# A change to a kernel

A Trainium2 kernel in raw Bass. Each change is traced through the code before it is run; then its result is given, and at the end why.

## The inputs

From the reference program:

~~~python
D_MODEL = 2048
BATCH = 1
SEQ = 256
DEPTH = 1
D_CONV = D_MODEL // 2
CONV_WIDTH = 3
N_HEADS = 16
N_KV_HEADS = 4
HEAD_DIM = 64
D_ATTN = N_HEADS * HEAD_DIM
D_KV = N_KV_HEADS * HEAD_DIM
WINDOW = 128
BLOCK = 128
ROPE_THETA = 10000.0
N_BRANCH = 2
D_FF = 5632
EPS = 1e-6
SPLIT_SIZES = (D_CONV, D_CONV, D_CONV, D_ATTN, D_KV, D_KV, D_MODEL, D_MODEL)
SPLIT_POINTS = tuple(int(p) for p in np.cumsum(SPLIT_SIZES)[:-1])
D_IN_PROJ = int(sum(SPLIT_SIZES))
D_MIX = D_MODEL
CONV_CH = D_MIX // 2
N_Q_HEADS = (D_MIX - CONV_CH) // HEAD_DIM
N_KV_HEADS_2 = 2
GQA_GROUP = N_Q_HEADS // N_KV_HEADS_2
ATTN_CH = N_Q_HEADS * HEAD_DIM
KV_CH = N_KV_HEADS_2 * HEAD_DIM
IN_COLS = 2 * CONV_CH + ATTN_CH + 2 * KV_CH
CONV_K = 31
ROT_DIM = HEAD_DIM // 4
ROPE_THETA_2 = 500000.0
N_KEYS = 128
N_EXPERTS = N_KEYS * N_KEYS
PEER_HEADS = 8
PEER_KEY_DIM = 256
PEER_HALF = PEER_KEY_DIM // 2
PEER_TOPK = 16
PEER_CHUNK = 128
_drawn_inputs = setup_inputs
def setup_inputs(seed=0):
    out = dict(first_inputs(seed))
    for name, value in second_inputs(seed + 1).items():
        if name != "x":
            out[name + "_2"] = value
    return out
def setup_inputs(seed=0):
    import zlib
    import numpy as np
    out = dict(_drawn_inputs(seed))
    spreads = {}
    factors = {'b_gate': 4.656,
     'sink_logits': 8.0,
     'norm1_g_2': 2.89,
     'conv_ln_g_2': 13.504,
     'conv_ln_b_2': 13.058,
     'q_norm_g_2': 7.602,
     'k_norm_g_2': 8.0,
     'attn_sinks_2': 164.902,
     'conv_dw_b_2': 6.001,
     'norm2_g_2': 5.788}
    for name, (base, spread) in spreads.items():
        noise = np.random.default_rng([zlib.crc32(name.encode()), seed]).standard_normal(out[name].shape)
        drawn = base * np.exp(spread * noise) if base else spread * noise
        out[name] = __import__('jax').numpy.asarray(drawn.astype(out[name].dtype))
    for name, factor in factors.items():
        out[name] = (out[name] * factor).astype(out[name].dtype)
    return out
~~~

## The kernel

This version passes the check below. Parts that the changes do not touch are left out, as marked.

~~~python
from contextlib import ExitStack
import numpy as np
import concourse.bass as bass
from concourse import mybir
F32 = mybir.dt.float32
F32R = mybir.dt.float32r
BF16 = mybir.dt.bfloat16
I32 = mybir.dt.int32
U32 = mybir.dt.uint32
ALU = mybir.AluOpType
ACT = mybir.ActivationFunctionType
AX = mybir.AxisListType
D = 2048
S = 256
# ... lines 15 to 18 left out
CONSTS = {}
PARAMS = {}
def _columns(table, sizes):
    at = 0
    for name, n in sizes:
        table[name] = (at, n)
        at += n
    return at
# ... lines 27 to 30 left out
def constants():
    c = np.zeros((128, N_CONST), np.float32)
    def put(name, a):
        at, n = CONSTS[name]
        c[:, at:at + n] = np.asarray(a, np.float32).reshape(128, n)
# ... lines 36 to 80 left out
def _program(nc, a, out, ctx):
    def sem(name):
        return ctx.enter_context(nc.semaphore(name))
    PE, DV, AC, PO, SP = [Engine(sem("s_" + n)) for n in ("pe", "dve", "act", "pool", "sp")]
    base = [16640]
    def at(name, shape, dt=F32, offset=None):
# ... lines 87 to 93 left out
    CONST = at("CONST", [128, N_CONST])
    PAR = at("PAR", [128, N_PARAM])
    SINK = at("SINK", [128, 2, 16])
    QKG = at("QKG", [128, 2, 64])
    SM = at("SM", [128, 256])
    ROT = at("ROT", [128, 12, 16])
    POSI = at("POSI", [128, 2], I32)
    RES = at("RES", [128, 2, D])
    UN = at("UN", [128, 2, D])
    gb_at = base[0]
    GB = at("GB", [128, D])
    RAW = at("RAW", [128, NRAW, 1024])
    HI = at("HI", [128, NHI, 1024], F32R)
    LO = at("LO", [128, NHI, 1024], F32R)
    XX = at("XX", [128, 16, 2, S], F32R)
    XH, XL = XX[:, :, 0, :], XX[:, :, 1, :]
    STAGE = at("STAGE", [128, 16, S], offset=base[0])
    FH = at("FH", [128, 16, S], F32R)
    UF = at("UF", [128, 16, S], offset=base[0])
    FL = at("FL", [128, 16, S], F32R)
    arena = base[0]
    def over(name, shape, where, dt=F32):
        return at(name, shape, dt, offset=arena + where)
# ... lines 117 to 150 left out
    OH2 = at("OH2", [128, 2, 4, 128, 2], BF16, offset=gb_at)
    TG = at("TG", [128, 128, 3, 2], BF16, offset=gb_at + 4 * K)
    TR = at("TR", [128, 2, S], offset=gb_at + 6 * K)
    mask1_at = const_at + 4 * CONSTS["mask1"][0]
    BP = at("BP", [128, 2, S], offset=const_at + 4 * CONSTS["mask2"][0])
    TAB = at("TAB", [128, 2, S], BF16, offset=mask1_at)
    KEYS2 = at("KEYS2", [128, 128, 2], BF16, offset=mask1_at + K)
# ... lines 158 to 240 left out
    background = []
    beside = []
# ... lines 243 to 252 left out
    def step():
        advance(evacuations)
        advance(beside)
        owed[0] += rate[0]
        while owed[0] >= 1:
            owed[0] -= 1
            advance(background)
    def pause(n):
        for _ in range(n):
            yield
# ... lines 263 to 274 left out
    def flush():
        settle()
        while background or beside:
            advance(background)
            advance(beside)
# ... lines 280 to 364 left out
    def spare_two():
        t_next[0] += t_next[0] % 2
        (i, _, fr), (i2, _, fr2) = spare(), spare()
        assert i % 2 == 0 and i2 == i + 1
        return i, PS[:, 2048 + 512 * i:3072 + 512 * i], [fr, fr2]
# ... lines 370 to 388 left out
    def scale_of_both(m, box):
        ss, v, y1, y2, y = (SM[:, 232 + at:232 + at + n] for at, n in ((0, 4), (4, 2), (6, 2), (8, 2), (10, 2)))
# ... lines 391 to 411 left out
    def normed(scale_and_mark, gb, m_g, free, m_id=None):
# ... lines 413 to 418 left out
        for q in range(4):
# ... lines 420 to 422 left out
            for t in range(2):
                i, b, fr = spare()
# ... lines 425 to 429 left out
                m = PE.do(fn, m_un[q, t], fr, m_id or m_const)
# ... lines 431 to 439 left out
    def turned(g, gb, m_in, m_g, free, marks, m_un, m_un_read):
# ... lines 441 to 446 left out
        for t in range(2):
            i, b, fr = spare()
# ... lines 449 to 453 left out
            m = PE.do(fn, m_u[t], fr)
# ... lines 455 to 460 left out
    def spread(y, m_y, diag, r, *free):
        md = [AC.do(lambda e, t=t: e.activation(diag[:, t, :], ident, ACT.Copy, scale=y[:, t:t + 1]), m_y, *free)
              for t in range(2)]
        i, b, fr = spare()
# ... lines 465 to 469 left out
        m = PE.do(fn, md, fr)
# ... lines 471 to 478 left out
    def attention(nkv, q_tok, k_tok, v_tok, qt_, kt_, sc, pt, mask, sink, at0, m_in, res_box, seen):
        per = 8 // nkv
        m_q, m_k = [], []
        for t in range(2):
            for g in range(2):
                i, b, fr = spare()
# ... lines 485 to 489 left out
                m = PE.do(fn, fr, m_in)
# ... lines 491 to 495 left out
            i, b, fr = spare()
# ... lines 497 to 500 left out
            m_turn = PE.do(fn, fr, m_in)
# ... lines 502 to 507 left out
        stats = [[SM[:, at + 16 * j:at + 16 * j + 16] for j in range(5)] for at in (32, 112)]
# ... lines 509 to 513 left out
        def score(qt, g):
# ... lines 515 to 517 left out
            for r in range(2):
                i, b, fr = spare()
# ... lines 520 to 527 left out
                m = PE.do(fn, fr, m_q, m_k)
# ... lines 529 to 556 left out
        def turn_over(qt, g):
            got = []
            for kb in range(seen[qt]):
                i, b, fr = spare()
# ... lines 561 to 564 left out
                turned[g] = m = PE.do(fn, fr, m_div[g])
# ... lines 566 to 573 left out
        def values(qt, half):
            i, b, fr = spare()
# ... lines 576 to 585 left out
            pt_read[half] = m = PE.do(fn, fr, m_t[2 * half], m_t[2 * half + 1])
            h, l = (z[:, at0 + 4 * half:at0 + 4 * half + 4, 128 * qt:128 * qt + 128] for z in (FH, FL))
            t_free[i] = sp = split(h, l, b.rearrange("p (k s) -> p k s", k=4), m, res_box.get("dst_free"))
# ... lines 589 to 635 left out
        before = m_rope[-1] if m_rope else None
# ... lines 637 to 655 left out
        m_rope.append(DV.do(lambda e, t=t: e.tensor_copy(k_tok[:, t, :, 64:128], k_tok[:, t, :, 0:64]), w))
# ... lines 657 to 661 left out
    background.append(attention(4, q_tok, k_tok, V1, QT, KT, sc1, pt1, const("mask1"), SINK[:, 0, :], 0,
# ... lines 663 to 782 left out
    beside.append(scale_spread())
# ... lines 784 to 819 left out
        yield
        m = DV.do(lambda e: e.tensor_scalar(rot[2], rot[0], float(np.pi / 2), None, ALU.add), m)
        m = DV.do(lambda e: e.tensor_scalar(rot[3], rot[2], float(np.pi), None, ALU.is_gt), m)
        m = DV.do(lambda e: e.scalar_tensor_tensor(out=rot[2], in0=rot[3], scalar=-TWO_PI, in1=rot[2],
                                                   op0=ALU.mult, op1=ALU.add), m)
        yield
        PI_ = 3.1415925
        m1 = DV.do(lambda e: e.tensor_scalar(rot[0], rot[0], PI_, -PI_, ALU.min, ALU.max), m)
        m2 = DV.do(lambda e: e.tensor_scalar(rot[2], rot[2], PI_, -PI_, ALU.min, ALU.max), m)
        m_sin = AC.do(lambda e: e.activation(rot[4], rot[0], ACT.Sin), m1)
        m_cos = AC.do(lambda e: e.activation(rot[5], rot[2], ACT.Sin), m2)
    background.append(rotations())
    ff_free = [mix_ready, mix_ready]
    zf_free = [mix_ready, mix_ready]
    sum_free[id(BF)] = [mix_ready, m_sq]
    m_down = m_mix_read
    n_ff = 0
    for n, th in enumerate(thirds):
        act_ready = []
        for q in th:
            av, gv = AV[n_ff % 2], GV[n_ff % 2]
            silu = []
            def first(m, av=av, silu=silu):
                silu.append(AC.do(lambda e: e.activation(av[:], av[:], ACT.Silu), m))
            def second(m, av=av, gv=gv, silu=silu, j=4 * (q - th[0]), i=n_ff % 2, act_ready=act_ready, m_down=m_down):
                m = DV.do(lambda e: e.tensor_tensor(gv[:], gv[:], av[:], ALU.mult), m, silu[0])
                ff_free[i] = split(FH[:, j:j + 4, :], FL[:, j:j + 4, :], gv[:], m, m_down)
                act_ready.append(ff_free[i])
            for i, (dst, c0, then) in enumerate(((av, 4 * q, first), (gv, 44 + 4 * q, second))):
                z, marks = ZF[i], []
                ms = [product_both(x_ready, z[:, 2 * b:2 * b + 2, :], BF, lambda i=i: zf_free[i]) for b in range(2)]
                zf_free[i] = marks
                evacuations.append(centred(dst, z, c0, ms, ff_free[n_ff % 2], marks, then))
            n_ff += 1
        if n == 2:
            m_res_read, m_x_read = m_un, mm_done[-1]
            x_marks, m_un, m_un_read = [None] * 4, [], []
        for g in range(4):
            pair, banks, m = product(True, 4 * len(th), FH, FL, lambda k: act_ready[k // 4])
            if n == 2:
                acc_free[pair] = residual_both(banks, m, g, m_res_read)
            else:
                acc_free[pair] = residual(banks, m, g, False, m_un)
        if n == 0:
            m_gb1 = DV.do(lambda e: e.tensor_tensor(GB1[:], GB1[:], GB[:], ALU.mult), m_gb, m_gb1)
        m_down = mm_done[-1]
    late.clear()
    advance(evacuations)
    late_ready = lambda k: x_marks[k // 4]
    box, m_res, arena_free = {}, [], [m_un, ff_free, m_junk]
    R2, RD2 = STAGE[:, 8, :], STAGE[:, 9, :].rearrange("p (t s) -> p t s", t=2)
    m_r2 = []
    def scales():
        yield
        yield
        yield from scale_of_both(m_ssq[0], box)
        m_r2.append(spread(*box["both"], RD2, R2, m_down))
        yield
        y1, m_y1 = box["first"]
        for q in range(4):
            for t in range(2):
                m_res.append(scaled(RES, y1, GB, q, t, m_y1, m_gb, m_un))
            yield
    beside.append(scales())
    BI = UF[:].rearrange("p c s -> p (c s)")[:, 0:1280]
    m_bi = PO.dma(lambda e: e.dma_start(BI, rows(a["b_qkv_2"])), l_bi, m_down)
    CV = GB[:].rearrange("p (c s) -> p c s", c=8)
    m_pad = []
    m_cv = [None] * 8
    def causal(cs, m_h, taps):
        n = 0
        for c in cs:
            m_cv[c] = DV.do(lambda e, c=c: e.tensor_scalar(CV[:, c, :], HP[:, c, 0:S], par("cw2", 31 * c),
                                                           par("cb2", c), ALU.mult, ALU.add), m_h, m_pad, m_res)
        yield
        for k in range(1, 31):
            for c in cs:
                m_cv[c] = DV.do(lambda e, c=c, k=k: e.scalar_tensor_tensor(
                    out=CV[:, c, :], in0=HP[:, c, k:k + S], scalar=par("cw2", 31 * c + k), in1=CV[:, c, :],
                    op0=ALU.mult, op1=ALU.add), m_cv[c])
# ... lines 900 to 911 stand in the diff
        for k in ks:
            diagonal(c, k)
            if k % 2:
                yield
    def causal_pe(cs, m_h):
        for c in cs:
# ... lines 918 to 930 stand in the diff
                                                                           ALU.add), m, m_res)
            held.discard(i)
            yield
    def conv_input(p, m_h):
        pair, banks, m = product(False, 16, XH, XL, late_ready)
        if p == 0:
            m_pad.append(DV.do(lambda e: e.memset(HP[:, :, 0:30], 0.0), arena_free))
        r = R2.unsqueeze(1).to_broadcast([128, 2, S])
        sg, hp = (SG[:, (2 * p) % 4:(2 * p) % 4 + 2, :], HP[:, 2 * p:2 * p + 2, 30:286])
        m_g = DV.do(lambda e: e.tensor_tensor(sg, two(banks[1]), r, ALU.mult), m, m_h, m_r2, arena_free)
        m_v = DV.do(lambda e: e.tensor_tensor(hp, two(banks[0]), r, ALU.mult), m)
        acc_free[pair] = [m_g, m_v]
        box2["dst_free"].append(m_v)
        m_sg = [AC.do(lambda e, c=c: e.activation(sg[:, c, :], sg[:, c, :], ACT.Sigmoid,
                                                  bias=par("b2", 8 + 2 * p + c)), m_g) for c in range(2)]
        return [DV.do(lambda e, c=c: e.scalar_tensor_tensor(
            out=hp[:, c, :], in0=hp[:, c, :], scalar=par("b2", 2 * p + c), in1=sg[:, c, :], op0=ALU.add,
            op1=ALU.mult), m_v, m_sg[c]) for c in range(2)]
    box2 = {"dst_free": [m_down]}
    m_h = conv_input(0, None)
# ... lines 951 to 957 stand in the diff
        pair, banks, m = product(True, 16, XH, XL, late_ready, width=w)
        free = []
        for t in range(2):
            d = Z2[:, t, 512 * g:512 * g + w]
            y, m_y = box["both"]
            r = DV.do(lambda e, d=d, g=g, w=w, t=t, y=y, b=banks[t]: e.scalar_tensor_tensor(
                out=d, in0=b[:, 0:w], scalar=y[:, t:t + 1], in1=BI[:, 512 * g:512 * g + w], op0=ALU.mult,
                op1=ALU.add), m, m_y, m_bi, arena_free)
            free.append(r)
# ... lines 967 to 973 stand in the diff
        sq = un[:, 2048 * t:2048 * t + 1152]
        ss, v, y = (SM[:, 112 + 20 * (3 * t + i):112 + 20 * (3 * t + i) + 18] for i in range(3))
        m = AC.do(lambda e: e.activation(sq, Z2[:, t, 0:1152], ACT.Square), z_done[t], m_un_read)
        m_qk.append(AC.do(lambda e: e.activation(V2[:, t, :], Z2[:, t, 1152:1280], ACT.Copy), z_done[t]))
        yield
        m = DV.do(lambda e: e.tensor_reduce(ss, sq.rearrange("p (h d) -> p h d", d=64), AX.X, ALU.add), m)
        yield
        m = rstd(ss, 1.0 / 64, v, y, m)
        yield
        m = DV.do(lambda e: e.tensor_tensor(z, z, y.unsqueeze(2).to_broadcast([128, 18, 64]), ALU.mult), m)
        yield
        m = [DV.do(lambda e, i=i, lo=lo, n=n: e.tensor_tensor(
            z[:, lo:lo + n, :], z[:, lo:lo + n, :], QKG[:, i, :].unsqueeze(1).to_broadcast([128, n, 64]), ALU.mult),
            m, m_small) for i, lo, n in ((0, 0, 16), (1, 16, 2))]
        yield
        r1, r2 = z[:, :, 0:8], z[:, :, 8:16]
        c, s = (w[:, t, :].unsqueeze(1).to_broadcast([128, 18, 8]) for w in (cos2, sin2))
        w4 = [un[:, 2048 * t + 1200 + 144 * i:2048 * t + 1344 + 144 * i].rearrange("p (h d) -> p h d", d=8)
              for i in range(4)]
        ms = [DV.do(lambda e, o=o, r=r, f=f: e.tensor_tensor(o, r, f, ALU.mult), m, m_sin, m_cos)
              for o, r, f in ((w4[0], r1, c), (w4[1], r2, s), (w4[2], r2, c), (w4[3], r1, s))]
        yield
        m1 = DV.do(lambda e: e.tensor_tensor(r1, w4[0], w4[1], ALU.subtract), ms)
        m2 = DV.do(lambda e: e.tensor_tensor(r2, w4[2], w4[3], ALU.add), ms)
        kz = Z2[:, t, 1024:1152].rearrange("p (k d) -> p k d", k=2)
        m3 = [DV.do(lambda e, j=j: e.tensor_copy(KD2[:, t, :, 64 * j:64 * j + 64], kz), m1, m2) for j in range(2)]
        m_qk.extend([m1, m2, m3])
        yield
# ... lines 1002 to 1015 stand in the diff
        advance(on_pe)
    while beside:
        advance(beside)
    box1["pt_read"] = box2["sc_free"]
    un_free.append(box2["sc_free"])
    rate[0] = 1
    conv_ready = []
    def layer_normed():
        nonlocal m_gb, m_keys
        i, b, fr = spare()
        held.add(i)
        mu = b[:, 0:S]
        HV = HP[:].rearrange("p c s -> p (c s)")[:, 0:2048].rearrange("p (c s) -> p c s", c=8)
        def summed(o, src, c, m):
            return PE.do(lambda e: e.matmul(o, const("mean"), src[:, c, :], start=c == 0, stop=c == 7,
                                            skip_group_check=True), m)
        for c in range(8):
            m = summed(mu, CV, c, [fr, m_cv[c]])
            if c == 3:
                yield
        yield
        i2, b, fr = spare()
        held.add(i2)
        var = b[:, 0:S]
        quarters, m_sq = [], []
        for q in range(4):
            c2 = slice(2 * q, 2 * q + 2)
            quarters.append(DV.do(lambda e, c2=c2: e.tensor_tensor(
                CV[:, c2, :], CV[:, c2, :], mu.unsqueeze(1).to_broadcast([128, 2, S]), ALU.subtract), m))
            m_sq.append(AC.do(lambda e, c2=c2: e.activation(HV[:, c2, :], CV[:, c2, :], ACT.Square), quarters[q],
                              m_cv))
            if q % 2:
                yield
        t_free[i] = quarters
        held.discard(i)
        for q in range(4):
            for c in (2 * q, 2 * q + 1):
                m = summed(var, HV, c, [fr, m_sq[q]])
            if q == 1:
                yield
        yield
        vv, yy = SG[:, 0, :], SG[:, 1, :]
        t_free[i2] = m = DV.do(lambda e: e.tensor_copy(SG[:, 2, :], var), m)
        held.discard(i2)
        m_yy = rstd(SG[:, 2, :], 1.0, vv, yy, m)
        yield
        for half in range(2):
            c4 = slice(4 * half, 4 * half + 4)
            m = DV.do(lambda e, c4=c4: e.tensor_tensor(CV[:, c4, :], CV[:, c4, :], yy.unsqueeze(1).to_broadcast(
                [128, 4, S]), ALU.mult), m_yy)
            ms = [AC.do(lambda e, c=c: e.activation(HV[:, c, :], CV[:, c, :], ACT.Silu, bias=par("lnb", c),
                                                    scale=par("lng", c)), m)
                  for c in range(4 * half, 4 * half + 4)]
            yield
            conv_ready.append(split(FH[:, 4 * half:4 * half + 4, :], FL[:, 4 * half:4 * half + 4, :],
                                    HV[:, 4 * half:4 * half + 4, :], ms, m_down, dg_read, m_bi_read))
            yield
        m_gb = PO.dma(lambda e: e.dma_start(GB[:], rows(a["norms"][4])), l_gb2, ms)
        m_keys = PO.dma(lambda e: e.dma_start(KEYT[:], a["keys"]), l_keys, box2["pt_read"], ms)
    m_keys = None
    background.append(layer_normed())
    for g in range(4):
        pair, banks, m = product(True, 8, FH, FL, lambda k: [box2[0], box2[1]], k0=8)
        acc_free[pair] = residual(banks, m, g, False, m_res)
    flush()
    for g in range(4):
        pair, banks, m = product(True, 8, FH, FL, lambda k: conv_ready[k // 4])
        acc_free[pair] = residual(banks, m, g, True, m_res)
    x_ready, m_un, m_un_read = normed(scale_of(4, m_ssq[0]), GB, m_gb, m_x_read)
    NEG = -3.0e38
    chosen = [None, None]
    def best(v, idx, s, m):
        m = DV.do(lambda e: e.max(v[:, 0:8], s), m)
        ma = DV.do(lambda e: e.max_index(idx[:, 0:8], v[:, 0:8], s), m)
        m = DV.do(lambda e: e.match_replace(s, v[:, 0:8], s, NEG), m, ma)
        m = DV.do(lambda e: e.max(v[:, 8:16], s), m)
        return DV.do(lambda e: e.max_index(idx[:, 8:16], v[:, 8:16], s), m, ma)
    last_choice = [None]
    def choose(t, g):
        T = TK[:, t, :]
# ... lines 1096 to 1100 left out
        which, sm = W[:, 288:304].bitcast(BF16), W[:, 352:354]
# ... lines 1102 to 1104 left out
        before = last_choice[0]
# ... lines 1106 to 1153 left out
    def against_keys(g, qh, m_qh):
        for t in range(2):
            i, b, fr = spare()
# ... lines 1157 to 1161 left out
            m = PE.do(fn, fr, m_qh, m_keys)
            qh_free[g % 2] = m
            d = SUB[:, t, 4 * g:4 * g + 4, :]
            t_free[i] = AC.do(lambda e, b=b, d=d: e.activation(d, b.rearrange("p (k s) -> p k s", k=4), ACT.Copy), m,
                              conv_ready, box2["pt_read"], box2[1])
# ... lines 1167 to 1170 left out
    for g in range(4):
        pair, banks, m = product(False, 16, XH, XL, x_ready)
        qh = QH[g % 2]
        acc_free[pair] = m_qh = [AC.do(lambda e, i=i, qh=qh, b=banks[i]: e.activation(
            qh[:, 2 * i:2 * i + 2, :], two(b), ACT.Copy), m, qh_free[g % 2], box2["pt_read"], conv_ready)
            for i in range(2)]
        evacuations.append(against_keys(g, qh, m_qh))
        background.extend(choose(t, g) for t in range(2))
    m_tab = []
    def tables():
        turned = []
        for t in range(2):
            i, b, fr = spare()
# ... lines 1184 to 1187 left out
            turned.append((i, b, PE.do(fn, fr, chosen)))
# ... lines 1189 to 1213 left out
    def gates(r, spread):
        marks = []
        built = [None, None]
        def build(blk):
            k, ts, qs = blk % 2, slice(8 * blk, 8 * blk + 8), slice(4 * blk, 4 * blk + 4)
            def pairs(i, n):
                return TAB[:, i, ts].rearrange("p (q j) -> p q j", j=2).unsqueeze(2).to_broadcast([128, 4, n, 2])
            m_oh = DV.do(lambda e: e.tensor_tensor(
                OH2[:, k], KEYS2[:].unsqueeze(1).to_broadcast([128, 4, 128, 2]), pairs(1, 128), ALU.is_equal),
                m_tab, oh_read[k])
            m = DV.do(lambda e: e.tensor_tensor(
                EQ[:, k], KEYS2[:, 32 * r:32 * r + 32, :].unsqueeze(1).to_broadcast([128, 4, 32, 2]), pairs(0, 32),
                ALU.is_equal), m_tab, oh_read[k])
            built[k] = [m_oh, DV.do(lambda e: e.tensor_tensor(
                GOH[:, k], EQ[:, k].unsqueeze(2).to_broadcast([128, 4, 3, 32, 2]),
                TG[:, qs].unsqueeze(3).to_broadcast([128, 4, 3, 32, 2]), ALU.mult), m)]
        def accumulated(k, b, fr):
# ... lines 1231 to 1237 left out
            return PE.do(fn, built[k], fr)
        def side_by_side(k, b, fr):
# ... lines 1240 to 1245 left out
            return PE.do(fn, built[k], fr)
        apart = r > 1
        build(0)
        yield
        for blk in range(32):
            k = blk % 2
            if blk < 31:
                build(blk + 1)
            for _ in range(spread if blk % 4 else max(spread - 1, 1)):
                yield
            if apart:
                i, b, fr = spare_two()
                m_pe = oh_read[k] = side_by_side(k, b, fr)
# ... lines 1259 to 1266 left out
            if k == 0:
                i, b, fr = spare()
            m_pe = oh_read[k] = accumulated(k, b, fr if k == 0 else None)
# ... lines 1270 to 1314 left out
    def first_gates():
        nonlocal hb_free
        gm_read[1] = list(chosen)
        yield from pause(3)
# ... lines 1319 to 1324 left out
    def first_blocks():
        nonlocal hb_free
        for j in range(4):
# ... lines 1328 to 1331 left out
            m_moved[j] = AC.do(lambda e, j=j: e.activation(blocks(GM[0], j), blocks(UF, j), ACT.Copy), m_first[j],
                               staged[2][j])
            yield
            hb_free = weighted(1, j, [staged[1][j], hb_free], blocks(STAGE, j), HB[:], [m_moved[j]] * 8)
# ... lines 1336 to 1339 left out
    background.extend([first_gates(), first_blocks()])
    up_staged(GM[2], staged[0], m_keys_read)
    up_staged(STAGE[:], staged[1], None)
    up_staged(UF[:], staged[2], None)
# ... lines 1344 to 1360 left out
    background.extend([gates(1, 1), multiply_third()])
# ... lines 1362 to 1364 left out
    for c in range(2, 8):
        if c > 2:
            up(c, free, ready[c])
        if c in (2, 4):
            background.append(gates(c // 2 + 1, 3))
# ... lines 1370 to 1440 left out
~~~

## The check

Each version is built for the chip and then run in the instruction-level simulator with its race detector on. The run must end, and the outputs must be finite and agree with the reference within bounds. A version can fail by a data race, a semaphore race, a deadlock, NaN or inf, wrong values, a read of memory that it has not written, or a refusal by the build. The simulator fills memory that was never written with NaN and refuses most reads of bytes that still belong to an earlier tile.

## Change 1, to the kernel above

~~~diff
--- before.py
+++ after.py
@@ -900,12 +900,14 @@
                 n += 1
                 if n % taps == 0:
                     yield
-    DG = [z[:].rearrange("p c s -> p (c s)")[:, 0:2048].rearrange("p (i j) -> p i j", j=128) for z in (STAGE, UF)]
-    dg_read = [m_down] * 32
+    flat = STAGE[:].rearrange("p c s -> p (c s)")
+    DG = [flat[:, at:at + 128] for at in [*range(0, 2048, 128), *range(3072, 4096, 128)]]
+    dg_read = [m_down] * len(DG)
     diagonals = []
     def diagonal(c, k):
-        n = len(diagonals) % 32
-        d = DG[n // 16][:, n % 16, :]
+        n = len(diagonals)
+        n = n if n < 24 else (n - 24) % 16
+        d = DG[n]
         diagonals.append((d, n, AC.do(lambda e: e.activation(d, ident, ACT.Copy, scale=par("cw2", 31 * c + k)),
                                       dg_read[n])))
     def build(c, ks):
@@ -918,13 +920,15 @@
             i, b, fr = spare()
             held.add(i)
             for k in range(31):
-                at = 31 * (c - cs[0]) + k
+                at = 31 * cs.index(c) + k
                 if at >= 8 and len(diagonals) < 31 * len(cs):
                     diagonal(cs[len(diagonals) // 31], len(diagonals) % 31)
                 d, n, m = diagonals[at]
                 dg_read[n] = m = PE.do(lambda e, c=c, k=k, d=d, b=b: e.matmul(
                     b[:, 0:S], d, HP[:, c, k:k + S], start=k == 0, stop=k == 30, skip_group_check=True),
-                    m, m_h, m_pad, fr if k == 0 else None)
+                    m, m_h[c // 7], m_pad, fr if k == 0 else None)
+                if n >= 16:
+                    box2["dst_free"].append(m)
                 if k % 4 == 3:
                     yield
             m_cv[c] = t_free[i] = DV.do(lambda e, c=c, b=b: e.tensor_scalar(CV[:, c, :], b[:, 0:S], par("cb2", c), None,
@@ -951,7 +955,7 @@
     beside.append(causal([0, 1], m_h, 3))
     m_h = conv_input(1, m_h)
     beside.append(causal([2, 3], m_h, 3))
-    background.append(build(6, range(16)))
+    background.append(build(4, range(24)))
     z_done = [[], []]
     for g in range(3):
         w = 512 if g < 2 else 256
@@ -967,7 +971,6 @@
             z_done[t].append(r)
         acc_free[pair] = free
     m_bi_read = free
-    dg_read[16:] = [m_bi_read] * 16
     m_qk = []
     def heads_normed(t):
         z = Z2[:, t, 0:1152].rearrange("p (h d) -> p h d", d=64)
@@ -1002,14 +1005,15 @@
     box2["sc_free"] = m_qk
     sc2 = UN[:].rearrange("p t (h k) -> p (t h) k", k=256)
     beside.insert(0, together(heads_normed(0), heads_normed(1)))
-    background.append(build(6, range(16, 31)))
+    background.append(pause(8))
     background.append(attention(2, Z2[:, :, 0:1024], KD2, V2, QT2, KT2, sc2, PT2, const("mask2"), SINK[:, 1, :], 8,
                                 m_qk, box2, (1, 2)))
     m_h = conv_input(2, m_h)
-    beside.append(causal([4, 5], m_h, 4))
+    m_h4 = m_h
     m_h = conv_input(3, m_h)
     m_x_read = mm_done[-1]
-    on_pe = [causal_pe((6, 7), m_h)]
+    beside.append(causal([5, 6], [m_h4, m_h], 4))
+    on_pe = [causal_pe((4, 7), [m_h4, m_h])]
     rate[0] = 2
     while on_pe or 1 not in box2:
         step()
~~~

### Trace

1. The hunks in order.
- Hunk 1: `DG` was 16 slots of 128 floats in `STAGE` plus 16 in `UF`. It becomes 24 slots, all in `STAGE`: floats 0 to 2047 (slots 0–15) and 3072 to 4095 (slots 16–23). The slot number was `len % 32`; it is now `n` below 24 and `(n - 24) % 16` after.
- Hunk 2: `causal_pe` uses `cs.index(c)` and `m_h[c // 7]`, and appends reads of slots 16–23 to `box2["dst_free"]`.
- Hunk 3: `build(6, range(16))` becomes `build(4, range(24))`.
- Hunk 4: `dg_read[16:] = [m_bi_read] * 16` goes.
- Hunk 5: the second build becomes `pause(8)`; channels 5 and 6 go to `causal` on DVE, 4 and 7 to `causal_pe`.

2. Placement. `STAGE` is made at `offset=base[0]` and `FH` follows at the same base, so `STAGE` shares bytes with `FH`: 16 chunks of 256 floats. Slots 0–15 are chunks 0–7 and slots 16–23 are chunks 12–15. `R2` is chunk 8 and `RD2` chunk 9, floats 2048 to 2559. Do the new slots touch them? The second range starts at 3072, so they do not. `BI` lies in `UF`, floats 0 to 1279, and no slot is there now. The removed `m_bi_read` assignment protected only slots over `UF`, so its removal closes. The layer norm's split still names `m_bi_read` itself.

3. First use of each slot. `dg_read = [m_down] * len(DG)` has 24 entries. `m_down` is the last down-product matmul mark, the last reader of `FH` chunks. The ACT copy of `ident` waits for it. All operands are the same kinds as before, SBUF F32 in and out, so they stay legal.

4. Channel indices. `conv_input(p)` returns marks for channels 2p and 2p+1. `m_h4` covers 4 and 5, `m_h` covers 6 and 7. In `causal_pe`, 4 // 7 = 0 picks `m_h4`, 7 // 7 = 1 picks `m_h`. `cs.index(4)` = 0 and `cs.index(7)` = 1, so `at` runs 0–30 and then 31–61. `causal([5, 6], [m_h4, m_h], 4)` waits for both. A nested wait list is already used in `arena_free`, which holds `ff_free`. Channels 0–3, 5, 6 on DVE and 4, 7 on PE fill all eight entries of `m_cv`. This closes.

5. Which diagonals exist when `causal_pe` starts? `build(4, range(24))` appends indices 0 to 23, for taps 0–23 of channel 4, in slots 0 to 23. How far `background` has been advanced depends on lines left out; taking the build as finished, `len(diagonals)` is 24.

6. The loop by hand, first trips. For `at` 0 to 7 no diagonal is made. At `at` = 0 the matmul reads slot 0 and sets `dg_read[0]`; likewise slots 1–7. At `at` = 8, `if at >= 8 and len(diagonals) < 31 * len(cs)` holds with 24 < 62. `diagonal(cs[24 // 31], 24)` makes index 24, channel 4 tap 24, in slot (24 - 24) % 16 = 0. Its ACT write waits for `dg_read[0]`, the matmul of `at` = 0. Safe. At `at` = 9, index 25 goes to slot 1 after matmul 1. In general trip `at` makes index `at` + 16.

7. Middle trips. At `at` = 15, index 31 (channel 7, tap 0) goes to slot 7, last read at trip 7. At `at` = 23, index 39 goes to slot 15, last read at trip 15. Both safe. Trips 16–23 read slots 16–23, which are never refilled.

8. Trip `at` = 24. Before the matmul, `len(diagonals)` is 40, and 40 < 62, so `diagonal` makes index 40 in slot (40 - 24) % 16 = 0. Slot 0 currently holds index 24, whose reader is the matmul of this very trip, not yet issued. Is there a wait that holds the ACT write back? It waits only for `dg_read[n]`, and `dg_read[0]` is still the mark of matmul 0. Then `d, n, m = diagonals[at]` takes index 24, also slot 0, with `m` the mark of the ACT write of index 24. The matmul waits for that older mark, `m_h[0]` and `m_pad`; `fr` is given only at `k == 0`.

9. Could another edge order the pair? ACT writing index 40 does not wait for PE matmul 24, which is traced afterwards. Matmul 24 does not wait for index 40: its mark `m` is 16 diagonals older. The two are traced back to back, so no other PE instruction between them picks up a later ACT mark. ACT and PE have separate instruction streams synchronised only by semaphores, as the Trainium skill's architecture page says. The write of tap 9 of channel 7 (index 40 = 31 + 9) and the read of tap 24 of channel 4 touch the same 512 bytes per partition with nothing ordering them.

10. Does step 5's assumption matter? If fewer than 24 had been built, `diagonals[at]` would trail by a different distance and the remaining build would interleave. With the build complete the distance is exactly 16, equal to the ring of 16, while the new diagonal is made before the read: one slot too few. The former code had 31 built, distance 23 in a ring of 32, so its refill always found the matmul's mark already recorded.

11. Last trips. The same collision occurs at `at` = 25 (index 41, slot 1) through `at` = 45 (index 61, slot (61 - 24) % 16 = 5, same as index 45). From 46 on, `len` is 62 and no more are made. At trip 40 index 56 goes to slot 0 over index 40 in the same way. So 22 trips are unguarded; if the ACT write wins, the convolution uses the wrong tap and is also numerically wrong.

12. Slots 16–23 against attention. `values` for half 1 splits into `FH` chunks 12–15 and waits for `res_box.get("dst_free")` as it stands then. The reads join that list at trips 16–23. Whether the tracing of `values` can precede trip 23 depends on the `advance` lines and on attention's yields, which are left out. `pause(8)` keeps about the pace of the replaced build's 8 yields (odd `k` from 17 to 29 gives 7). This stays open but is not needed.

13. The layer norm's `FH` chunks 0–7 write waits for all of `dg_read` and for the DVE product chain through `ms`. Its marks are each slot's last reader once `on_pe` has ended. This closes. `held` and `spare()` are unchanged, and `causal_pe` holds one PSUM bank at a time.

14. Weighing. The slot ring is a fault from trip 24, independent of engine timing: write and read of one slot with no semaphore path either way. The dst_free ordering is only possible. No wait in the changed code names an increment that never comes, so a hang is not expected, and all diagonals are written before they are read. The forecast is that the race detector reports a data race on a `DG` slot between the ACT copy and the PE matmul, before the wrong values would be compared.

Verdict before the run: it fails with a data race (chance of passing: 4 in 100).

### Result

The version failed with a data race.

~~~text
RaceCondition: Single-core race (core 0)
WRITE(STAGE_63) without proper synchronization with prior op READ(STAGE_63) which is PE instruction #9385, but this WRITE is only synchronized with PE instructions through #9360.
Prior Instruction I-26096 :  PE Matmult out=[dt.float32@PS_set+3072:[[4096, 128], [1, 256]]] in=[dt.float32@HP_88_set+1168:[[2288, 128], [1, 256]], dt.float32@STAGE_63_set:[[4096, 128], [1, 128]]] start_tensor_calc=False stop_tensor_calc=False tile_size=(128, 128) tile_position=(0, 0)  update:S[s_pe]++1
Current Instruction I-5686 : ACT Activation out=[dt.float32@STAGE_63_set:[[4096, 128], [1, 128]]] in=[dt.float32@CONST_49_set:[[1672, 128], [1, 128]], 0, dt.float32@PAR_50_set+650:[[696, 128], [1, 1]], 0] func=ActivationFunctionType.Copy  update:S[s_act]++1
  Fi
~~~

## Trying a fix

Step 8 found it. The message's `HP_88` offset 1168 is 4 * 286 + 24, channel 4 tap 24: PE #9385 reads slot 0, while the ACT write is synchronized only through #9360. A repair must trace each refill after the old slot's matmul; delaying the first refill does so.

~~~diff
--- before.py
+++ after.py
@@ -922,5 +922,5 @@
             for k in range(31):
                 at = 31 * cs.index(c) + k
-                if at >= 8 and len(diagonals) < 31 * len(cs):
+                if at >= 16 and len(diagonals) < 31 * len(cs):
                     diagonal(cs[len(diagonals) // 31], len(diagonals) % 31)
                 d, n, m = diagonals[at]
~~~

With 24 built, trip `at` makes index `at` + 8, so its slot was last read at trip `at` - 8 or, for the first sixteen refills, at `at` - 16, and that mark is recorded. Index 61 appears at trip 53, before its read. The chief risk is step 12's open point: `values` might be traced before trips 16 to 23 join `dst_free`. The unseen pacing of `background` also matters, but the patch leaves it unchanged. Chance of passing: 77 in 100.

The patched version passed the check.

The run confirms that a first refill at trip 16 removes the race and that nothing else in the check fails; the patched version was not run on a chip. The patch cures the fault. It gives up lead: with the prebuild finished, which rests on left-out lines, refills are made 8 trips ahead of their read, not 16. The order of `values` and `dst_free`, named as the chief risk, rests on left-out lines and is shown only by the passing run.

## Why change 1 failed

The deciding rule comes from the code: a slot's last read must be recorded in `dg_read` before the refill takes its mark. `diagonal` runs before the matmul of the same trip, so a distance equal to the ring finds a mark one lap old. Before the change, a distance of 23 in a ring of 32 kept the lines safe. The values could be wrong on a chip too, since the Trainium skill's architecture page calls unsynchronised access by two engines a real hazard; this was not run there.

The trace in hindsight. The forecast was right. Step 8 decided it, and steps 9 and 11 hold on recount: trips 24 to 45 are 22 unguarded refills.

Step 12 is false in "the replaced build's 8 yields": the odd `k` from 17 to 29 give 7, as its own bracket counts.

Step 5 assumed a finished prebuild, with the `advance` lines left out; the reported pair fits that assumption. Step 12's doubt about `dst_free` was left open on unprinted lines. The patched version has the same code there and the simulator accepted it, which does not settle the chip.

To carry over. When a change alters a ring of buffers, its prefill or the trip of its first refill, compare the refill distance with the ring size: if the refill is traced before the read of the same trip, the distance must be at most the ring size less one, or the recorded mark is one lap old.
